# A change to a kernel

A Trainium2 kernel in raw Bass. Each change is traced through the code before it is run; then its result is given, and at the end why.

## The inputs

From the reference program:

~~~python
D_MODEL = 1024
BATCH = 1
SEQ = 512
DEPTH = 2
DEC_BATCH = 8
DEC_SEQ = 8
PAST_LEN = 2048
PAGE_SIZE = 128
N_MIXERS = 2
N_MLA_LAYERS = (DEPTH + 1) // 2
N_MLSTM_LAYERS = DEPTH // 2
MLA_HEADS = 16
MLA_NOPE = 64
MLA_ROPE = 32
MLA_V = 64
Q_RANK = 384
KV_RANK = 256
MLA_IN = Q_RANK + KV_RANK + MLA_ROPE
MLA_SCALE = (MLA_NOPE + MLA_ROPE) ** -0.5
ROPE_BASE = 10000.0
Q_BLOCK = 128
MLSTM_HEADS = 4
MLSTM_DK = 128
MLSTM_DV = 256
MLSTM_QK = MLSTM_HEADS * MLSTM_DK
MLSTM_HV = MLSTM_HEADS * MLSTM_DV
MLSTM_IN = 2 * MLSTM_QK + 2 * MLSTM_HV + 2 * MLSTM_HEADS
MLSTM_CHUNK = 64
GATE_CAP = 15.0
D_FF = 2816
PLE_DIM = 256
NORM_EPS = 1e-6
kernel_name = 'hybrid_mla_mlstm_macaron_step'
~~~

The reference program's inputs, by name, type and shape:

~~~text
x_prompt: float32 [1, 512, 1024]
x_sample: float32 [8, 8, 1024]
cache_ckv: float32 [1, 160, 128, 256]
cache_krope: float32 [1, 160, 128, 32]
state_C: float32 [1, 8, 4, 128, 256]
state_n: float32 [1, 8, 4, 128]
state_m: float32 [1, 8, 4]
page_table: int32 [8, 16]
p_prompt: float32 [2, 1, 512, 256]
p_sample: float32 [2, 8, 8, 256]
g_ffa: float32 [2, 1024]
w_ffa_in: float32 [2, 1024, 5632]
w_ffa_out: float32 [2, 2816, 1024]
g_mix: float32 [2, 1024]
g_ffb: float32 [2, 1024]
w_ffb_in: float32 [2, 1024, 5632]
w_ffb_out: float32 [2, 2816, 1024]
g_ple: float32 [2, 1024]
w_ple_gate: float32 [2, 1024, 1024]
w_ple_proj: float32 [2, 256, 1024]
w_mla_in: float32 [1, 1024, 672]
g_q_lat: float32 [1, 384]
g_kv_lat: float32 [1, 256]
w_uq: float32 [1, 384, 16, 96]
w_uk: float32 [1, 256, 16, 64]
w_uv: float32 [1, 256, 16, 64]
w_mla_out: float32 [1, 1024, 1024]
w_mlstm_in: float32 [1, 1024, 3080]
b_igate: float32 [1, 4]
b_fgate: float32 [1, 4]
g_mlstm_head: float32 [1, 1024]
w_mlstm_out: float32 [1, 1024, 1024]
g_final: float32 [1024]
~~~

## The kernel

This version passes the check below. Parts that the changes do not touch are left out, as marked.

~~~python
from contextlib import ExitStack
import numpy as np
import concourse.bass as bass
from concourse import mybir
ACT = mybir.ActivationFunctionType
ALU = mybir.AluOpType
AX = mybir.AxisListType
F32 = mybir.dt.float32
F32R = mybir.dt.float32r
BF16 = mybir.dt.bfloat16
P = 128
D = 1024
NC_D = D // P
FF = 2816
NC_F = FF // P
TP, TS = 512, 64
T = TP + TS
TA = 320
SPANS = (slice(0, TA), slice(TA, T))
NB, TB = 8, 8
NTT = 5
EPS = 1e-6
NH, NOPE, ROPE, VD = 16, 64, 32, 64
# ... lines 24 to 26 left out
LH, DK, DV = 4, 128, 256
# ... lines 28 to 62 left out
def hybrid_step(nc, ins, outs):
    I = ins
    with ExitStack() as ctx:
# ... lines 66 to 108 left out
        ps = nc.psum_tensor("ps", [P, 8, 512], F32)
        ps = ctx.enter_context(ps)
# ... lines 111 to 136 left out
        oTh = mu.put("oTh", [P, NC_D, T], F32R)
        oTl = mu.put("oTl", [P, NC_D, T], F32R)
        ckv = mu.put("ckv", [P, 2, T])
        krT = mu.put("krT", [P, T])
        QA = mu.put("QA", [P, 3, NB * TB * NH])
        wuv = mu.put("wuv", [P, 2, NH * VD])
# ... lines 143 to 149 left out
        S = mu2.put("S", [P, 2, KEYS + P - TS])
# ... lines 151 to 155 left out
        PT = mxx.put("PT", [P, 2, 1280])
        Vp = mxx.put("Vp", [P, 4, P])
        Kp = mxx.put("Kp", [P, 2, TP])
# ... lines 159 to 169 left out
        KO = [0, 4 * P, 7 * P, 9 * P]
# ... lines 171 to 177 left out
        pv_ready, ov_hi, ov_lo = sem("pv_ready"), sem("ov_hi"), sem("ov_lo")
# ... lines 179 to 188 left out
        def mla_loads(sp, load):
# ... lines 190 to 193 left out
            last = w[:, :, QR + KR - 64:QR + KR + ROPE]
            load(PM + 5, 0, lambda d: [(d[:, :, 0:96], last, 48),
                                       (d[:, :, 96:112], w[:, :, QR + KR + 16:QR + KR + 32], 32),
                                       (d[:, :, 112:128], w[:, :, QR + KR:QR + KR + 16], 32)])
            uq = I["w_uq"][0].rearrange("(c p) h d -> p c (h d)", p=P)
            uk = I["w_uk"][0].rearrange("(c p) h d -> p c (h d)", p=P)
            def head(k, i, first=False):
                h = i * 4 + k
                e = NOPE + ROPE
                def parts(d):
                    out = [(d[:, 0:3, 0:e], uq[:, :, bass.ds(h * e, e)], 32),
                           (d[:, 0:3, 96:112], uq[:, :, bass.ds(h * e + 80, 16)], 16 if k % 2 == 0 else 32),
                           (d[:, 0:3, 112:128], uq[:, :, bass.ds(h * e + 64, 16)], 16 if k % 2 == 0 else 48)]
                    if k % 2 == 0:
                        out.append((d[:, 3:5, :], uk[:, :, bass.ds(h * NOPE, P)], 48))
                    return out
                if not first and k % 2 == 0:
                    sp.wait_ge(panel_used, PH + k - 2 + i * 4)
                load(PH + k, i * 4, parts, free=first or k % 2 == 1)
            for k in range(4):
                head(k, 0, True)
            sp.wait_ge(panel_used, PM + 6)
            sp.wait_ge(u_ready, 22)
            sp.dma_start(wuv[:, :, :], I["w_uv"][0].rearrange("(c p) h d -> p c (h d)", p=P)).then_inc(wuv_ready, 16)
            def page_group(b, g, s):
                sp.wait_ge(wuv_ready, 32)
                for k in range(4):
                    page = sp.value_load(ptab[0:1, bass.ds(b * NPG + 4 * g + k, 1)], min_val=0,
                                         max_val=I["cache_ckv"].shape[1] - 1)
                    q = s * NPG + 4 * g + k
                    sp.dma_start(pages[:, q, 0:KR], I["cache_ckv"][0][bass.ds(page, 1), :, :].rearrange("a k r -> (a k) r")
                                 ).then_inc(pg[s * 4 + g], 16)
                    sp.dma_start(pages[:, q, KR:KR + ROPE],
                                 I["cache_krope"][0][bass.ds(page, 1), :, :].rearrange("a k r -> (a k) r")
                                 ).then_inc(pg[s * 4 + g], 16)
            sp.wait_ge(kr_ready, 1)
            for g in range(3):
                page_group(0, g, 0)
            with sp.Fori(1, 4) as i:
                for k in range(4):
                    head(k, i)
            sp.wait_ge(ct_taken, 2 * NTT)
            for j in range(NTT):
                n = P if j < 4 else TS
                a = outs["ckv_prompt"][0, 0, j * P:(j + 1) * P, :] if j < 4 else outs["ckv_sample"][0].rearrange("b t r -> (b t) r")
                b = outs["kr_prompt"][0, 0, j * P:(j + 1) * P, :] if j < 4 else outs["kr_sample"][0].rearrange("b t r -> (b t) r")
                sp.dma_start(a, ckt[0:n, j, 0:KR]).then_inc(stored, 16)
                sp.dma_start(b, ckt[0:n, j, KR:KR + ROPE]).then_inc(stored, 16)
            wo = I["w_mla_out"][0].rearrange("(c p) n -> p c n", p=P)
            for k in range(4):
# ... lines 244 to 250 stand in the diff
                    page_group(b, g, b)
            with sp.Fori(0, 3) as i:
                for s in range(2):
                    for g in range(4):
                        sp.wait_ge(spv, 5 * s + g + 1 + i * 10)
                        page_group(i * 2 + s + 2, g, s)
            for k in range(4, 8):
                load(PO + k, 0, lambda d: [(d, wo[:, :, k * P:(k + 1) * P], UNIT)])
        def mla_lowers(pool, lower, stage):
            for k in range(6):
                lower(PM + k, 0, 8)
            stage("mla_heads", [3] * 4, 4)
            def scale(b, db):
                pool.wait_ge(s_inv, b + 1 + db)
                pool.tensor_tensor(S[:, b % 2, 512:KEYS], S[:, b % 2, 512:KEYS],
                                   mx[:, b % 2, 7:8].to_broadcast([P, KEYS - 512]), ALU.mult).then_inc(sp_pool, 1)
            lower(PO, 0, 8)
            with pool.Fori(0, NB // 2) as i:
                scale(0, i * 2)
                scale(1, i * 2)
            for k in range(1, 8):
                lower(PO + k, 0, 8)
        def mla_acts(act, upper, root, square, norm):
            for k in range(6):
                upper(PM + 1 + k, 0, 8 if k < 5 else 3)
                if k == 0:
                    root(norm, D); norm += 1
                if k == 4:
                    root(norm, QR, rl); norm += 1
                    for c in range(3):
                        act.wait_ge(zq_ready, c + 1)
                        act.activation(cqh[:, c, :], zc[:, c, :], ACT.Copy).then_inc(cqh_act, 1)
            root(norm, KR, rl); norm += 1
            def softmax_exp(h, dyn, s, banks):
                for n in range(4):
                    act.wait_ge(nm_ready, 4 * h + max(n + 1, 2) + dyn * 4)
                    act.activation(PP[:, s, QT[n]:QT[n] + (n + 1) * P], banks[n], ACT.Exp, bias=st[:, s, n:n + 1],
                                   accum_out=st[:, s, 4 + n:5 + n]).then_inc(ex_ready, 1)
            with act.Fori(0, 4) as i:
                for j in (0, 1):
                    h = 2 * j
                    d4, d2 = i * 4, i * 2
                    upper(PH + 1 + h, i * 4, 3)
                    act.wait_ge(panel_used, PH + h + 1 + d4)
                    act.activation(Q[0:64, 0, :], slot(0)[0:64, :], ACT.Copy).then_inc(qn_taken, 1)
                    act.wait_ge(kv_ready, 3 * j + 1 + i * 6)
                    act.activation(Kp[0:64, 0, :], ps[0:64, 2, :], ACT.Copy).then_inc(k_taken, 1)
                    act.activation(Kp[0:64, 1, :], ps[64:128, 2, :], ACT.Copy).then_inc(k_taken, 1)
                    upper(PH + 2 + h, i * 4, 3 if j == 0 else 8)
                    act.wait_ge(panel_used, PH + h + 2 + d4)
                    act.activation(Q[0:64, 1, :], slot(0)[0:64, :], ACT.Copy).then_inc(qn_taken, 1)
                    for hh in (0, 1):
                        softmax_exp(h + hh, d4, hh, score_banks(hh))
# ... lines 304 to 314 stand in the diff
                act.activation(KT[0:ROPE, n % 2, 2, :], ps[0:ROPE, 2, :], ACT.Copy).then_inc(kt_act, 1)
            def step(b, db, first, last):
                if not last:
                    for g in range(5):
                        if g < 3:
                            kt_copy(4 * b + g + 1, db * 4)
                        if g == 4 and b < NB - 1:
                            kt_copy(4 * b + 4, db * 4)
                        act.wait_ge(mx_dve, 5 * b + g + 1 + db * 5)
                        n = 512 if g < 4 else TS
                        act.activation(S[:, b % 2, g * 512:g * 512 + n], ps[:, 3 + (5 * b + g) % 2, 0:n], ACT.Copy
                                       ).then_inc(s_act, 1)
                if not first:
                    act.wait_ge(spv, 5 * b + db * 5)
                    act.activation(QA[:, 0, bass.ds((b - 1 + db) * P, P)], ps[:, 6, 0:P], ACT.Copy).then_inc(o_act, 1)
                if not last:
                    act.wait_ge(snm, b + 1 + db)
                    act.wait_ge(s_act, 5 * b + 5 + db * 5)
                    act.activation(S[:, b % 2, 0:KEYS], S[:, b % 2, 0:KEYS], ACT.Exp, bias=mx[:, b % 2, 5:6],
                                   accum_out=mx[:, b % 2, 6:7]).then_inc(sex, 1)
            kt_copy(0, 0)
            step(0, 0, True, False)
            with act.Fori(0, 3) as i:
                step(1, i * 2, False, False)
                step(2, i * 2, False, False)
            step(7, 0, False, False)
            step(8, 0, False, True)
            for q in (0, 1):
                act.wait_ge(sv_ready, q + 1)
                for s in (0, 1):
                    rows = slice(64 * s, 64 * s + 64)
                    src = ps[rows, q, :].rearrange("p (j s t) -> p j s t", s=2, t=TS)[:, :, s, :]
                    act.activation(oTh[rows, 4 * q:4 * q + 4, TP:T], src, ACT.Copy).then_inc(sv_hi, 1)
            square("mla_out", 8)
            return norm
        def mla_dves(dve, v, link, rms, added):
            rms()
            cols = lambda c: gn[:, c:c + 1]
            link(dve.memset(krT[:, :], 0.0))
            link(dve.memset(acc[:, 0:T], 0.0))
            t0 = T0["mla_in"]
            a0 = AC["q"]
            link(dve.tensor_scalar(gql[:, 0:3], gn[:, GCOL["q"]:GCOL["q"] + 3], SCALE, None, ALU.mult))
            for k in range(6):
                dve.wait_ge(panel_used, PM + k + 1)
                dve.tensor_tensor(zc[:, k, :], slot(t0 + k), r[:, :], ALU.mult).then_inc(tile_taken, 1)
                dve.wait_ge(tile_taken, t0 + k + 1)
                if k == 3:
                    rms(rl)
                    link(dve.memset(acc[:, 0:T], 0.0))
                if k < 5:
# ... lines 366 to 372 left out
                if k == 4:
                    for c in range(3):
                        dve.wait_ge(cqh_act, c + 1)
                        dve.tensor_tensor(cql[:, c, :], zc[:, c, :], cqh[:, c, :].bitcast(F32), ALU.subtract).then_inc(cq_ready, 1)
# ... lines 377 to 383 left out
            for s in (0, 1):
                link(dve.tensor_copy(Kp[64:96, s, :], krT[64:96, 0:TP]))
            dve.tensor_copy(krS[0:ROPE, :], krT[64:96, TP:T]).then_inc(kr_ready, 1)
            for j in range(NTT):
                n = P if j < 4 else TS
                dve.wait_ge(ct_ready, j + 1)
                b = 2 + j % 2
                dve.tensor_copy(ckt[0:n, j, 0:KR], ps[0:n, b, 0:KR]).then_inc(ct_taken, 1)
                dve.tensor_copy(ckt[0:n, j, KR:KR + ROPE], ps[0:n, b, KR + 64:KR + 96]).then_inc(ct_taken, 1)
            dve.wait_ge(ct_taken, 2 * NTT)
            dve.memset(st[:, 0, 0:1], 0.0).then_inc(ov_lo, 1)
            def rope_query(h, hh, dh):
                dve.wait_ge(panel_used, PH + h + 1 + dh)
                link(dve.tensor_tensor(qtmp[64:96, :], slot(0)[96:128, :], rope[96:128, :], ALU.mult))
                link(dve.tensor_tensor(Q[64:96, hh, :], slot(0)[64:96, :], rope[64:96, :], ALU.mult))
                dve.tensor_tensor(Q[64:96, hh, :], Q[64:96, hh, :], qtmp[64:96, :], ALU.add).then_inc(qr_taken, 1)
                dve.wait_ge(qr_taken, h + 1 + dh)
                dst = QA[0:ROPE, 2, :].rearrange("p (t h) -> p t h", h=NH)[:, :, bass.ds(h + dh, 1)]
                link(dve.tensor_copy(dst, Q[64:96, hh, TP:T].rearrange("p (t a) -> p t a", a=1)))
            LP = 2 * 3 + 2
            c0 = v["chain"]
            with dve.Fori(0, 4) as i:
                v["dyn"] = i * (2 * LP)
                for j in (0, 1):
                    h, d4 = 2 * j, i * 4
                    assert v["chain"] == c0 + j * LP
                    rope_query(h, 0, d4)
                    dve.wait_ge(kv_ready, 3 * j + 2 + i * 6)
                    dve.tensor_copy(WT[0:64, 0, :], ps[0:64, 4, 0:KR]).then_inc(wt_taken, 1)
                    dve.tensor_copy(WT[0:64, 1, :], ps[64:128, 4, 0:KR]).then_inc(wt_taken, 1)
                    rope_query(h + 1, 1, d4)
                    for hh in (0, 1):
                        banks = score_banks(hh)
                        for n in range(4):
                            dve.wait_ge(sc_ready, 4 * (h + hh) + max(n + 1, 2) + d4 * 4)
                            dve.tensor_reduce(out=st[:, hh, n:n + 1], in_=banks[n], axis=AX.X, op=ALU.max,
                                              negate=True).then_inc(nm_ready, 1)
                    for hh in (0, 1):
                        dve.wait_ge(ex_ready, 4 * (h + hh) + 4 + d4 * 4)
                        link(dve.reciprocal(st[:, hh, 8:12], st[:, hh, 4:8]))
                        for n in range(4):
                            o = PP[:, hh, QT[n]:QT[n] + (n + 1) * P]
                            dve.tensor_scalar(o, o, st[:, hh, 8 + n:9 + n], None, ALU.mult).then_inc(pp_ready, 1)
                        if hh:
                            continue
                        dve.wait_ge(kv_ready, 3 * j + 3 + i * 6)
                        dve.tensor_copy(Vp[:, :, :].rearrange("p a d -> p (a d)"), ps[:, 1, :]).then_inc(v_taken, 1)
                        dve.wait_ge(qa_ready, j + 1 + i * 2)
                        for s in (0, 1):
                            dst = QA[:, 0:2, :].rearrange("p c (t h) -> p c t h", h=NH)[:, :, :, bass.ds(h + s + d4, 1)]
                            src = ps[:, 4, 256 + 128 * s:384 + 128 * s].rearrange("p (c t a) -> p c t a", c=2, a=1)
                            dve.tensor_copy(dst, src).then_inc(qa_taken, 1)
                    for hh in (0, 1):
                        dve.wait_ge(tr_ready, h + hh + 1 + d4)
# ... lines 438 to 451 stand in the diff
            def kt_copy(n, dn):
                dve.wait_ge(kt_ready, n + 1 + dn)
                dve.tensor_copy(KT[:, n % 2, 1, :], ps[:, 1, :]).then_inc(kt_dve, 1)
            def pts_copy(n, dn, g):
                dve.wait_ge(pts_ready, n + 1 + dn)
                if g < 4:
                    dve.tensor_copy(PTs[:, n % 2, :], ps[:, 5, :]).then_inc(pts_taken, 1)
                else:
                    dve.tensor_copy(PTs[0:TS, n % 2, 0:P], ps[0:TS, 5, 0:P]).then_inc(pts_taken, 1)
            def ahead(b, db):
                link(dve.tensor_copy(QAb[:, b % 2, 0:2, :], QA[:, 0:2, bass.ds((b + db) * P, P)]))
                dve.tensor_copy(QAb[0:ROPE, b % 2, 2, :], QA[0:ROPE, 2, bass.ds((b + db) * P, P)]).then_inc(qab_ready, 1)
            def step(b, db, first, last):
                if not last:
                    kt_copy(4 * b + 1, db * 4)
                for g in range(5):
                    if not last and 0 < g < 3:
                        kt_copy(4 * b + g + 1, db * 4)
                    if not last and g == 4 and b < NB - 1:
                        kt_copy(4 * b + 4, db * 4)
                    if not first and g:
                        pts_copy(5 * (b - 1) + g, db * 5, g)
                    if not last:
                        dve.wait_ge(ss_sc, 5 * b + g + 1 + db * 5)
                        n = 512 if g < 4 else TS
                        dve.reduce_max(mx[:, b % 2, g:g + 1], ps[:, 3 + (5 * b + g) % 2, 0:n], AX.X).then_inc(mx_dve, 1)
                    if not first and g == 0:
                        pts_copy(5 * (b - 1) + g, db * 5, g)
                if not first:
                    dve.wait_ge(spv, 5 * b + db * 5)
                    dve.tensor_copy(QA[:, 1, bass.ds((b - 1 + db) * P, P)], ps[:, 7, 0:P]).then_inc(o_dve, 1)
                if not last:
                    dve.wait_ge(mx_dve, 5 * b + 5 + db * 5)
                    dve.tensor_reduce(out=mx[:, b % 2, 5:6], in_=mx[:, b % 2, 0:5], axis=AX.X, op=ALU.max,
                                      negate=True).then_inc(snm, 1)
                    if b < NB - 1:
                        ahead(b + 1, db)
                    dve.wait_ge(sex, b + 1 + db)
                    dve.reciprocal(mx[:, b % 2, 7:8], mx[:, b % 2, 6:7]).then_inc(s_inv, 1)
                    dve.wait_ge(s_inv, b + 1 + db)
                    dve.tensor_scalar(S[:, b % 2, 0:512], S[:, b % 2, 0:512], mx[:, b % 2, 7:8], None, ALU.mult).then_inc(sp_ready, 1)
            ahead(0, 0)
            kt_copy(0, 0)
            link(dve.memset(S[:, :, KEYS:KEYS + P - TS], 0.0))
            step(0, 0, True, False)
            c0 = v["chain"]
            with dve.Fori(0, 3) as i:
                v["dyn"] = i * 2
                step(1, i * 2, False, False)
                step(2, i * 2, False, False)
            assert v["chain"] == c0 + 2
            v["chain"], v["dyn"] = c0 + 6, 0
            step(7, 0, False, False)
            step(8, 0, False, True)
            for q in (0, 1):
                for s in (0, 1):
                    rows = slice(64 * s, 64 * s + 64)
                    dve.wait_ge(sv_hi, 2 * q + s + 1)
                    src = ps[rows, q, :].rearrange("p (j s t) -> p j s t", s=2, t=TS)[:, :, s, :]
# ... lines 511 to 517 stand in the diff
        def mla_pes(pe, v, products, sums, tiles, xgh, xgl):
            mm, tr = nc.tensor.matmul, nc.tensor.transpose
            hooks = {5: {6: lambda: sums(2)}}
            for k in range(6):
                pe.wait_ge(tile_taken, T0["mla_in"] + k - 1)
                products(PM + k, 0, 8, xgh, xgl, slot(T0["mla_in"] + k),
                         waits=(lambda n: pe.wait_ge(xg_ready, XG["mix0"] + n + 1)) if k == 0 else None, at=hooks.get(k))
                if k in (0, 3):
                    sums(8 if k == 0 else 3)
            pe.wait_ge(ckv_ready, 2)
            pe.wait_ge(tile_taken, T0["mla_in"] + 6)
            for j in range(NTT):
                n = P if j < 4 else TS
                b = 2 + j % 2
                if j >= 2:
                    pe.wait_ge(ct_taken, 2 * j - 2)
                for c in range(3):
                    src = ckv[:, c, j * P:j * P + n] if c < 2 else krT[:, j * P:j * P + n]
                    ins = tr(ps[0:n, b, c * P:(c + 1) * P], src, ident)
                ins.then_inc(ct_ready, 1)
            pe.wait_ge(cq_ready, 3)
            pe.wait_ge(wuv_ready, 32)
            pe.wait_ge(ov_lo, 1)
            with pe.Fori(0, 4) as i:
                for j in (0, 1):
                    h, d4, d2 = 2 * j, i * 4, i * 2
                    def query(hh):
                        products(PH + h + hh, d4, 3, lambda n: cqh[:, n, :], lambda n: cql[:, n, :], slot(0))
                    query(0)
                    rw = raw[:, (PH + h + 0) % RAW, :, :]
                    for c in range(2):
                        ins = mm(ps[:, 2, :], rw[:, 3 + c, :], ckv[:, c, 0:TP], start=c == 0, stop=c == 1)
                    ins.then_inc(kv_ready, 1)
                    for c in range(2):
                        ins = tr(ps[:, 4, c * P:(c + 1) * P], rw[:, 3 + c, :], ident)
                    ins.then_inc(kv_ready, 1)
                    pe.wait_ge(qn_taken, h + 1 + d4)
                    pe.wait_ge(qr_taken, h + 1 + d4)
                    query(1)
                    def scores(hh):
                        banks = score_banks(hh)
                        pe.wait_ge(qn_taken, h + hh + 1 + d4)
                        pe.wait_ge(qr_taken, h + hh + 1 + d4)
                        pe.wait_ge(k_taken, 2 * j + 2 + i * 4)
                        for n in range(4):
# ... lines 563 to 569 stand in the diff
                        for c in range(2):
                            ins = mm(ps[:, 1, kt * P:(kt + 1) * P], ckv[:, c, kt * P:(kt + 1) * P],
                                     wuv[:, c, bass.ds((d2 + j) * P, P)], start=c == 0, stop=c == 1)
                    ins.then_inc(kv_ready, 1)
                    pe.wait_ge(wt_taken, 2 * j + 2 + i * 4)
                    pe.wait_ge(qn_taken, h + 2 + d4)
                    for s in (0, 1):
                        for c in (0, 1):
                            ins = mm(ps[:, 4, 256 + 128 * s + 64 * c:320 + 128 * s + 64 * c],
                                     WT[0:64, s, c * P:(c + 1) * P], Q[0:64, s, TP:T], start=True, stop=True)
                    ins.then_inc(qa_ready, 1)
                    for hh in (0, 1):
                        pe.wait_ge(pp_ready, 4 * (h + hh) + 4 + d4 * 4)
                        bank = pt_banks[hh]
                        where = [ps[:, bank[0], :], ps[:, bank[1], :], ps[:, bank[2], :], ps[:, bank[2], 256:512]]
                        for kt in range(4):
                            for n in range(kt, 4):
                                ins = tr(where[kt][:, (n - kt) * P:(n - kt + 1) * P],
                                         PP[:, hh, QT[n] + kt * P:QT[n] + (kt + 1) * P], ident)
                        ins.then_inc(tr_ready, 1)
                        if hh == 0:
                            continue
                        pe.wait_ge(v_taken, j + 1 + d2)
                        pe.wait_ge(qa_taken, 2 * j + 2 + i * 4)
# ... lines 594 to 604 stand in the diff
                pe.wait_ge(pg[s * 4 + g], 128 * (b // 2 + 1) + (db // 2 if isinstance(db, int) else db) * 64)
                if n:
                    pe.wait_ge(kt_act, n + db * 4)
                    pe.wait_ge(kt_dve, n + db * 4)
                for k in range(4):
                    for c in range(3):
                        w = P if c < 2 else ROPE
                        ins = tr(ps[0:w, c, k * P:(k + 1) * P], pages[:, s * NPG + 4 * g + k, c * P:c * P + w], ident)
                ins.then_inc(kt_ready, 1)
            def scores_s(b, db, g):
                m = 5 * b + g
                bank = ps[:, 3 + m % 2, :]
                s = b % 2
                if g == 0:
                    pe.wait_ge(qab_ready, b + 1 + db)
                if m >= 2:
                    pe.wait_ge(s_act, m - 1 + db * 5)
                    pe.wait_ge(mx_dve, m - 1 + db * 5)
                if g < 4:
                    pe.wait_ge(kt_act, 4 * b + g + 1 + db * 4)
                    pe.wait_ge(kt_dve, 4 * b + g + 1 + db * 4)
                    for c in range(3):
                        w = P if c < 2 else ROPE
                        ins = mm(bank, QAb[0:w, s, c, :], KT[0:w, g % 2, c, :], start=c == 0, stop=c == 2)
                else:
                    mm(bank[:, 0:TS], QAb[:, s, 0, :], ckv[:, 0, TP:T], start=True, stop=False)
                    mm(bank[:, 0:TS], QAb[:, s, 1, :], ckv[:, 1, TP:T], start=False, stop=False)
                    mm(bank[:, 0:TS], QAb[0:ROPE, s, 2, :], krS[0:ROPE, :], start=False, stop=False)
                    ins = mm(bank[:, 0:TS], idb, cb[:, bass.ds(B_SAMPLE + (b + db) * TS, TS)], start=False, stop=True)
                ins.then_inc(ss_sc, 1)
            def probs_t(b, db, g):
                n, s = 5 * (b - 1) + g, (b - 1) % 2
                if g == 0:
                    pe.wait_ge(sp_ready, b + db)
                if g == 1:
                    pe.wait_ge(sp_pool, b + db)
                if n:
                    pe.wait_ge(pts_taken, n + db * 5)
                if g < 4:
                    for k in range(4):
                        ins = tr(ps[:, 5, k * P:(k + 1) * P], S[:, s, g * 512 + k * P:g * 512 + (k + 1) * P], ident)
                else:
                    ins = tr(ps[:, 5, 0:P], S[:, s, 2048:2048 + P], ident)
                ins.then_inc(pts_ready, 1)
            def out_s(b, db, g):
                n, s = 5 * (b - 1) + g, (b - 1) % 2
                pe.wait_ge(pts_taken, n + 1 + db * 5)
                if g == 0 and b > 1:
                    pe.wait_ge(o_act, b - 1 + db)
                    pe.wait_ge(o_dve, b - 1 + db)
                if g < 4:
                    for k in range(4):
                        for c in (0, 1):
                            ins = mm(ps[:, 6 + c, 0:P], pages[:, s * NPG + 4 * g + k, c * P:(c + 1) * P],
                                     PTs[:, n % 2, k * P:(k + 1) * P], start=g == 0 and k == 0, stop=False)
                else:
                    for c in (0, 1):
                        ins = mm(ps[:, 6 + c, 0:P], ckt[0:TS, 4, c * P:(c + 1) * P], PTs[0:TS, n % 2, 0:P],
# ... lines 663 to 692 left out
            lat = QA[:, 0:2, :].rearrange("p c (t h) -> p c t h", h=NH)
            for q in (0, 1):
                for h in range(8 * q, 8 * q + 8):
                    for c in (0, 1):
                        ins = mm(ps[:, q, (h % 8) * TS:(h % 8 + 1) * TS], wuv[:, c, (h // 2) * P:(h // 2 + 1) * P],
# ... lines 698 to 700 left out
            tiles("mla_out", 8, 1, lambda n: oTh[:, n, :], lambda n: oTl[:, n, :], 2, 4)
# ... lines 702 to 709 left out
        kt = lu.put("kt", [P, NTT, LH, DK])
# ... lines 711 to 764 left out
        def mlstm_loads(sp, load):
# ... lines 766 to 769 left out
            with sp.Fori(0, 4) as i:
                for k in range(4):
                    load(IP + k, i * 4, lambda d: [(d, w[:, :, bass.ds((i * 4 + k) * P, P)], UNIT)])
# ... lines 773 to 775 left out
            with nc.allow_non_contiguous_dma(reason="four stabilisers a row"):
                sp.wait_ge(m_ready, 1)
                sp.dma_start(outs["m_prompt"][0].rearrange("b h -> h b"), RD[0:LH, TP - 1:TP]).then_inc(stored, 16)
                sp.dma_start(outs["m_sample"][0].rearrange("b h -> h b"),
                             RD[0:LH, TP:T].rearrange("h (b t) -> h b t", t=TB)[:, :, TB - 1]).then_inc(stored, 16)
# ... lines 781 to 801 left out
        def mlstm_lowers(pool, lower, stage):
# ... lines 803 to 807 left out
            for h in range(LH):
# ... lines 809 to 814 left out
                for c in (2 * h, 2 * h + 1):
                    pool.wait_ge(l_hi, c + 1)
                    pool.tensor_tensor(gTl[:, c, :], so[:, c, :], gTh[:, c, :].bitcast(F32),
                                       ALU.subtract).then_inc(l_lo, 1)
            for k in range(2, 8):
                lower(LO + k, 0, 8)
        def mlstm_acts(act, upper, root, square, norm):
# ... lines 822 to 845 left out
            def decays(h):
# ... lines 847 to 850 left out
                for s in range(NTT):
# ... lines 852 to 854 left out
                    if s < 3:
                        ins = act.activation(Dm[:, SO[s] + P:SO[s + 1]], ps[:, B0, (s + 1) * P:TP], ACT.Exp, bias=bias, scale=-1.0)
                    ins.then_inc(l_D, 1)
            def weighted_keys(h):
                if h:
                    act.wait_ge(l_cp, h)
                for s in range(4):
                    ins = act.activation(kw[:, s, :], kt[:, s, h, :], ACT.Copy, scale=wC[:, 4 * s + h:4 * s + h + 1])
# ... lines 863 to 873 left out
            for h in range(LH):
# ... lines 875 to 888 left out
                for c in (0, 1):
                    act.wait_ge(l_out, 4 * h + 2 * c + 2)
                    act.activation(gTh[:, 2 * h + c, :], so[:, 2 * h + c, :], ACT.Copy).then_inc(l_hi, 1)
# ... lines 892 to 894 left out
        def mlstm_dves(dve, v, link, rms, added):
# ... lines 896 to 903 left out
            L = slice(0, LH)
            rows = lambda t: t[0:LH, 0:TP]
            segs = lambda t: t[0:LH, TP:T].rearrange("h (b t) -> h b t", t=TB)
# ... lines 907 to 922 left out
            def by_tokens(e):
# ... lines 924 to 926 left out
                if e < 4:
                    dst, dst_s = kt[:, 0:4, e, :], kt[0:TS, 4, e, :]
# ... lines 929 to 933 left out
            for t in range(16):
# ... lines 935 to 939 left out
                if t == 1:
                    dve.wait_ge(g_act, 3)
                    link(dve.tensor_scalar(RD[L, :], RD[L, :], 1.0, None, ALU.subtract))
# ... lines 943 to 948 left out
                if t == 3:
                    link(dve.scalar_tensor_tensor(out=RA[L, :], in0=RA[L, :], scalar=CAP, in1=RC[L, :],
                                                  op0=ALU.mult, op1=ALU.subtract))
# ... lines 952 to 957 left out
                    link(dve.tensor_tensor(RE[L, TS:2 * TS].rearrange("h (b t) -> h b t", t=TB), mb, segs(RB), ALU.subtract))
                    dve.tensor_tensor(RE[L, 2 * TS:2 * TS + NB].rearrange("h (b a) -> h b a", a=1),
                                      m0[0:LH, :].rearrange("h (b a) -> h b a", a=1), end, ALU.subtract).then_inc(g_dve, 1)
                if t >= 5:
                    by_tokens(t - 5)
                if t == 6:
# ... lines 964 to 972 left out
                    link(dve.tensor_tensor(wC[:, 0:16].rearrange("p (s h) -> p s h", h=LH),
                                           cols[:, 0:16].rearrange("p (s h) -> p s h", h=LH), mt_, ALU.subtract))
                    dve.tensor_tensor(wC[0:TS, 16:20], cols[0:TS, 16:20], cols[0:TS, 40:44], ALU.subtract).then_inc(wc_in, 1)
# ... lines 976 to 983 left out
            def stabilisers(h):
# ... lines 985 to 987 left out
                dve.tensor_tensor(Md[:, 0:TP].rearrange("p (s t) -> p s t", s=4),
                                  ps[:, B0, :].rearrange("p (s t) -> p s t", s=4), tri, ALU.add)
                dve.tensor_tensor(Md[0:TS, TP:T], ps[0:TS, B1, 0:TS], cf[0:TS, C_STRI:C_STRI + TS], ALU.add).then_inc(l_md, 1)
# ... lines 991 to 997 left out
            def inputs_of(h):
                dve.wait_ge(l_dec, h + 1)
                link(dve.tensor_tensor(diag, qk[:, 2 * h, TP:T].rearrange("p (b t) -> p b t", t=TB),
                                       dec[:, h % 2, 0:TS].rearrange("p (b t) -> p b t", t=TB), ALU.mult))
                ks = kt[0:TS, 4, h, :].rearrange("p (a d) -> p a d", a=1).to_broadcast([TS, NB, DK])
# ... lines 1003 to 1021 left out
            for h in range(LH):
# ... lines 1023 to 1064 left out
                for c in (0, 1):
                    gcol = gn[:, GCOL["head"] + 2 * h + c:GCOL["head"] + 2 * h + c + 1]
                    for part in (0, 1):
                        dve.wait_ge(l_turn, 3 * h + (1, 2, 3, 3)[2 * c + part])
                        src, t = (ps[:, (B5, B1)[c], :], slice(0, TP)) if part == 0 else \
                            (ps[:, B0, c * TS:(c + 1) * TS], slice(TP, T))
# ... lines 1071 to 1081 left out
        def mlstm_pes(pe, v, products, sums, tiles, xgh, xgl):
            mm, tr = nc.tensor.matmul, nc.tensor.transpose
# ... lines 1084 to 1086 left out
            def columns():
# ... lines 1088 to 1095 left out
                for h in range(LH):
                    mm(ps[:, 5, 300 + h:301 + h], cf[0:LH, C_SEL + h * P:C_SEL + (h + 1) * P], RB[0:LH, TP - 1:TP],
# ... lines 1098 to 1100 left out
            def by_tokens(e):
# ... lines 1102 to 1110 left out
                tr(ps[0:TS, b + 1, 0:P], src[:, TP:T], ident).then_inc(kv_t, 1)
# ... lines 1112 to 1117 left out
            def stabilisers(h):
# ... lines 1119 to 1124 left out
                mm(ps[:, B0, :], sel, RB[0:LH, 0:TP], start=True, stop=True)
                mm(ps[:, B1, 0:TS], sel, RB[0:LH, TP:T], start=True, stop=True)
                mm(ps[:, B1, TS:2 * TS + NB], sel, RE[0:LH, TS:2 * TS + NB], start=True, stop=True).then_inc(l_gb, 1)
            def scores(h):
# ... lines 1129 to 1133 left out
                for s in (0, 1, 4, 2, 3):
                    if s == 4:
                        mm(ps[0:TS, B3, 384:384 + TS], k[:, TP:T], q[:, TP:T], start=True, stop=True).then_inc(l_S, 1)
                        continue
                    bank, o = [(B2, 0), (B3, 0), (B4, 0), (B4, 256)][s]
                    mm(ps[:, bank, o:o + TP - s * P], k[:, s * P:(s + 1) * P], q[:, s * P:TP],
                       start=True, stop=True).then_inc(l_S, 1)
            def numerators(h, j):
# ... lines 1142 to 1150 left out
                for s in range(j + 1):
                    ins = mm(ps[:, (B5, B1, B5, B1)[j], 0:DV + 1], w[:, SO[s] + (j - s) * P:SO[s] + (j - s + 1) * P],
                             Vt[:, s, h, :], start=s == 0, stop=s == j)
                ins.then_inc(l_num, 1)
            def sample_numerators(h):
# ... lines 1156 to 1159 left out
                mm(out, SD[h % 2][0:TS, 1280:1280 + TS], Vt[0:TS, 4, h, :], start=True, stop=False)
                for b in range(NB):
                    ins = mm(out, qdm[:, b * TS:(b + 1) * TS], Cb[:, b, :], start=False, stop=b == NB - 1)
                ins.then_inc(l_num, 1)
            def states(h, b):
                if b >= 3:
                    pe.wait_ge(l_cn, NB * h + b - 2)
                mm(ps[:, (B2, B3, B4)[b % 3], 0:DV + 1], kwb[0:TS, b, :], Vt[0:TS, 4, h, :], start=True, stop=True).then_inc(l_cs, 1)
            def prompt_state(h):
                pe.wait_ge(l_kw, h + 1)
                pe.wait_ge(l_nu, 5 * h + 5)
                for s in range(4):
                    ins = mm(ps[:, B5, 0:DV + 1], kw[:, s, :], Vt[:, s, h, :], start=s == 0, stop=s == 3)
# ... lines 1173 to 1232 left out
        def _(sp):
# ... lines 1234 to 1239 left out
            def ffn_in(name, w):
                v = w.rearrange("(c p) n -> p c n", p=P)
                p0 = P0[name]
                def pair(i, k, dyn, free=True):
                    for half_ in (0, 1):
                        col = half_ * FF + (i * 2 + k) * P
                        load(p0 + 2 * k + half_, dyn, lambda d: [(d, v[:, :, bass.ds(col, P)], UNIT)], free)
# ... lines 1247 to 1252 left out
            def ffn_out(name, w):
                v = w.rearrange("(c p) n -> p c n", p=P)
                with sp.Fori(0, NC_D // 2) as i:
                    for k in (0, 1):
                        for q, (a, b) in enumerate(FF_PARTS):
                            load(P0[name] + 4 * k + q, i * 8,
                                 lambda d: [(d[:, 0:b - a, :], v[:, a:b, bass.ds((i * 2 + k) * P, P)], UNIT)])
            def ple(l):
# ... lines 1261 to 1263 left out
                def gate(p, c, dyn):
                    load(p, dyn, lambda d: [(d, g[:, :, bass.ds(c * P, P)], UNIT)])
                def proj(p, c, dyn):
                    load(p, dyn, lambda d: [(d[:, 0:2, :], w[:, :, bass.ds(c * P, P)], UNIT)])
# ... lines 1268 to 1294 left out
        def _(pool):
            def lower(p, dyn, n, place=None):
                hi, lo = place or (whi[:, p % SPLIT, :, :], wlo[:, p % SPLIT, :, :])
                pool.wait_ge(whi_ready, p - 7 + dyn)
                pool.tensor_tensor(lo[:, 0:n, :], raw[:, p % RAW, 0:n, :], hi[:, 0:n, :].bitcast(F32),
                                   ALU.subtract).then_inc(wlo_ready, 1)
# ... lines 1301 to 1321 left out
        def _(act):
# ... lines 1323 to 1327 left out
            def upper(p, dyn, n, place=None, back=1):
# ... lines 1329 to 1331 left out
                act.activation(hi[:, 0:n, :], raw[:, p % RAW, 0:n, :], ACT.Copy).then_inc(whi_ready, 1)
# ... lines 1333 to 1361 left out
            for c in range(NC_D):
                act.wait_ge(x_turned, c + 1)
                act.activation(x[:, c, :], flat(4 + 2 * (c % 2), T), ACT.Copy).then_inc(x_taken, 1)
# ... lines 1365 to 1371 left out
            for l in (0, 1):
# ... lines 1373 to 1383 left out
                def sigmoid(c, t, dyn):
                    act.wait_ge(tile_taken, t + 1 + dyn)
                    gc = sg[:, bass.ds(c, 1), :]
# ... lines 1387 to 1405 left out
                for c in range(NC_D if l == 0 else 0):
                    act.wait_ge(panel_used, p0 + 14)
                    act.wait_ge(acc_done, AC["ffa1"] + c + 1)
                    act.activation(xh[:, c, :], x[:, c, :], ACT.Copy,
# ... lines 1410 to 1416 left out
            for j in range(NTT):
                n = P if j < 4 else TS
                act.wait_ge(yt_ready, j + 1 if j < 4 else 9)
                act.activation(xin[0:n, j, 0:512], ps[0:n, 2 * j % 8, :], ACT.Copy, scale=rc[0:n, j:j + 1]).then_inc(y_act, 1)
        @block.vector
        def _(dve):
# ... lines 1423 to 1436 left out
            def lower_split(xf, c, name):
                hc = xh[:, bass.ds(c, 1), :].rearrange("p a t -> p (a t)")
                lc = xl[:, bass.ds(c, 1), :].rearrange("p a t -> p (a t)")
                dve.scalar_tensor_tensor(out=lc, in0=xf, scalar=gn[:, bass.ds(c + GCOL[name], 1)], in1=hc.bitcast(F32),
                                         op0=ALU.mult, op1=ALU.subtract).then_inc(xg_ready, 1)
            def after_x(xf, c, name, dyn, k, cdyn, cl):
                hc = xh[:, bass.ds(c, 1), :].rearrange("p a t -> p (a t)")
                dve.tensor_scalar(hc, xf, gn[:, bass.ds(c + GCOL[name], 1)], None, ALU.mult).then_inc(chain, 1)
# ... lines 1445 to 1449 left out
            def chunks(t0, name, tiles_ready, update):
# ... lines 1451 to 1453 left out
                with dve.Fori(0, NC_D // 2) as i:
                    for k in (0, 1):
                        c = i * 2 + k
                        tiles_ready(i, k)
                        xf = x[:, bass.ds(c, 1), :].rearrange("p a t -> p (a t)")
# ... lines 1459 to 1462 left out
            def ffn_in(name, ubase):
                p0, t0 = P0[name], T0[name]
                c0 = v["chain"]
                with dve.Fori(0, NC_F // 2) as i:
                    for k in (0, 1):
# ... lines 1468 to 1476 left out
                        hj = uh[:, bass.ds(j, 1), :].rearrange("p a t -> p (a t)")
                        lj = ul[:, bass.ds(j, 1), :].rearrange("p a t -> p (a t)")
                        dve.tensor_copy(hj, ub[:, :]).then_inc(chain, 1)
                        dve.wait_ge(chain, cl + 2 + i * 4)
                        dve.tensor_tensor(lj, ub[:, :], hj.bitcast(F32), ALU.subtract).then_inc(u_ready, 1)
# ... lines 1482 to 1495 left out
            def ple(l, nxt):
# ... lines 1497 to 1499 left out
                def gate(c, p, t, dyn):
                    dve.wait_ge(panel_used, p + 1 + dyn)
                    gc = sg[:, bass.ds(c, 1), :].rearrange("p a t -> p (a t)")
                    dve.tensor_tensor(gc, slot(t), r[:, :], ALU.mult).then_inc(tile_taken, 1)
                def proj(c, k, kdyn, p, t, dyn, cl, cdyn):
                    dve.wait_ge(panel_used, p + 1 + dyn)
                    dve.wait_ge(sg_ready, 8 * l + k + 1 + kdyn)
                    gc = sg[:, bass.ds(c, 1), :].rearrange("p a t -> p (a t)")
                    xf = x[:, bass.ds(c, 1), :].rearrange("p a t -> p (a t)")
# ... lines 1509 to 1512 left out
                    if l == 1:
                        yc = yT[:, bass.ds(c, 1), :].rearrange("p a t -> p (a t)")
                        dve.tensor_scalar(yc, xf, gn[:, bass.ds(c + GCOL[nxt], 1)], None, ALU.mult).then_inc(y_ready, 1)
# ... lines 1516 to 1522 left out
                for c in (0, 1):
# ... lines 1524 to 1526 left out
                    dve.tensor_tensor(ptl[:, c, :], flat(b, T), pth[:, c, :].bitcast(F32),
                                      ALU.subtract).then_inc(tile_taken, 1)
# ... lines 1529 to 1543 left out
            for c in range(NC_D):
# ... lines 1545 to 1548 left out
                dve.scalar_tensor_tensor(out=xl[:, c, :], in0=x[:, c, :], scalar=g, in1=xh[:, c, :].bitcast(F32),
                                         op0=ALU.mult, op1=ALU.subtract).then_inc(xg_ready, 1)
# ... lines 1551 to 1575 left out
        def _(pe):
            mm = nc.tensor.matmul
            v = {"norm": 0, "acc": 0}
            def products(p, dyn, n_chunks, mh, ml, out, first=True, last=True, waits=None, at=None, place=None):
# ... lines 1580 to 1582 left out
                for n in range(n_chunks):
# ... lines 1584 to 1588 left out
                    for t in SPANS:
                        mm(out[:, t], hi[:, n, :], xh_n[:, t], start=first and n == 0, stop=False)
                    for t in SPANS:
                        mm(out[:, t], hi[:, n, :], xl_n[:, t], start=False, stop=False)
                    end = last and n == n_chunks - 1
                    for t in SPANS:
                        ins = mm(out[:, t], lo[:, n, :], xh_n[:, t], start=False, stop=end)
                ins.then_inc(panel_used, 1)
            def sums(n_acc):
# ... lines 1598 to 1601 left out
                mm(ps[:, 4, :], every, acc[:, 0:512], start=True, stop=True)
                mm(ps[:, 5, 0:T - 512], every, acc[:, 512:T], start=True, stop=True).then_inc(ss_ready, 1)
            def sums_by_tokens():
                v["norm"] += 1
                pe.wait_ge(acc_done, v["acc"] + 8)
                for j in range(NTT):
                    ins = mm(ps[:, 5, 100 + j:101 + j], acc[:, j * P:(j + 1) * P], ones[:, 0:1], start=True, stop=True)
# ... lines 1609 to 1709 left out
def constants():
# ... lines 1711 to 1715 left out
    pos = np.concatenate([np.arange(TP), np.tile(_PAST + np.arange(TB), NB)]).astype(np.float32)
# ... lines 1717 to 1733 left out
    t = np.arange(P) // NH
# ... lines 1735 to 1738 left out
def layout(inputs):
    a = {n: np.ascontiguousarray(inputs[n]) for n in _INS}
    g = np.asarray
    rows = [g(inputs["g_ffa"])[0], g(inputs["g_mix"])[0], g(inputs["g_ffb"])[0], g(inputs["g_ple"])[0],
            g(inputs["g_ffa"])[1], g(inputs["g_mix"])[1], g(inputs["g_ffb"])[1], g(inputs["g_ple"])[1],
            g(inputs["g_final"]), g(inputs["g_mlstm_head"])[0], g(inputs["g_q_lat"])[0], g(inputs["g_kv_lat"])[0]]
    a["gains"] = np.ascontiguousarray(np.concatenate([r.reshape(-1, P) for r in rows]).T)
# ... lines 1746 to 1751 left out
    arrays, ins, outs = {}, {}, {}
    for name, a in layout(inputs).items():
        arrays[f"in_{name}"] = a
        ins[name] = nc.dram_tensor(f"in_{name}", a.shape, mybir.dt.from_np(a.dtype), kind="ExternalInput").ap()
# ... lines 1756 to 1760 left out
~~~

## The check

Each version is built for the chip and then run in the instruction-level simulator with its race detector on. The run must end, and the outputs must be finite and agree with the reference within bounds. A version can fail by a data race, a semaphore race, a deadlock, NaN or inf, wrong values, a read of memory that it has not written, or a refusal by the build. The simulator fills memory that was never written with NaN and refuses most reads of bytes that still belong to an earlier tile.

## Change 1, to the kernel above

~~~diff
--- before.py
+++ after.py
@@ -244,7 +244,7 @@
                 if k % 2 == 0:
                     sp.wait_ge(panel_used, PO + k - 2)
                 load(PO + k, 0, lambda d: [(d, wo[:, :, k * P:(k + 1) * P], UNIT)])
-            sp.wait_ge(pv_ready, NH)
+            sp.wait_ge(pv_ready, NH // 2)
             sp.wait_ge(qa_taken, 2 * NH // 2)
             for b in range(2):
                 for g in range(3 if b == 0 else 0, 4):
@@ -304,11 +304,9 @@
                     for hh in (0, 1):
                         act.wait_ge(tr_ready, h + hh + 1 + d4)
                         act.activation(PT[:, hh, 0:512], ps[:, pt_banks[hh][0], :], ACT.Copy).then_inc(tr_act, 1)
-                    for hh in (0, 1):
-                        act.wait_ge(pv_ready, h + hh + 1 + d4)
-                        rows = slice(64 * hh, 64 * hh + 64)
-                        act.activation(oTh[rows, bass.ds(i * 2 + j, 1), 0:TP].rearrange("p a t -> p (a t)"),
-                                       ps[rows, pv_bank[hh], :], ACT.Copy).then_inc(ov_hi, 1)
+                    act.wait_ge(pv_ready, j + 1 + d2)
+                    act.activation(oTh[:, bass.ds(i * 2 + j, 1), 0:TP].rearrange("p a t -> p (a t)"),
+                                   ps[:, pv_bank, :], ACT.Copy).then_inc(ov_hi, 1)
             def kt_copy(n, dn):
                 act.wait_ge(kt_ready, n + 1 + dn)
                 act.activation(KT[:, n % 2, 0, :], ps[:, 0, :], ACT.Copy)
@@ -438,14 +436,11 @@
                         b = pt_banks[hh]
                         dve.tensor_copy(PT[:, hh, KO[1]:KO[2]], ps[:, b[1], 0:384]).then_inc(tr_dve, 1)
                         dve.tensor_copy(PT[:, hh, KO[2]:1280], ps[:, b[2], 0:384]).then_inc(tr_dve, 1)
-                    for hh in (0, 1):
-                        dve.wait_ge(ov_hi, h + hh + 1 + d4)
-                        rows = slice(64 * hh, 64 * hh + 64)
-                        jj = i * 2 + j
-                        dve.tensor_tensor(oTl[rows, bass.ds(jj, 1), 0:TP].rearrange("p a t -> p (a t)"),
-                                          ps[rows, pv_bank[hh], :],
-                                          oTh[rows, bass.ds(jj, 1), 0:TP].rearrange("p a t -> p (a t)").bitcast(F32),
-                                          ALU.subtract).then_inc(ov_lo, 1)
+                    dve.wait_ge(ov_hi, j + 1 + i * 2)
+                    jj = i * 2 + j
+                    dve.tensor_tensor(oTl[:, bass.ds(jj, 1), 0:TP].rearrange("p a t -> p (a t)"), ps[:, pv_bank, :],
+                                      oTh[:, bass.ds(jj, 1), 0:TP].rearrange("p a t -> p (a t)").bitcast(F32),
+                                      ALU.subtract).then_inc(ov_lo, 1)
             assert v["chain"] == c0 + 2 * LP
             v["chain"] = c0 + 8 * LP
             v["dyn"] = 0
@@ -511,7 +506,7 @@
                     dve.tensor_tensor(oTl[rows, 4 * q:4 * q + 4, TP:T], src,
                                       oTh[rows, 4 * q:4 * q + 4, TP:T].bitcast(F32), ALU.subtract).then_inc(sv_lo, 1)
             added("mla_out", "ffb0")
-        pt_banks, pv_bank = [(7, 5, 6), (0, 2, 3)], [6, 7]
+        pt_banks, pv_bank = [(7, 5, 6), (0, 2, 3)], 4
         def score_banks(hh):
             a, b, c = (5, 6, 7) if hh == 0 else (2, 3, 0)
             return [ps[:, c, 0:P], ps[:, c, P:3 * P], ps[:, b, 0:3 * P], ps[:, a, :]]
@@ -563,7 +558,7 @@
                             mm(banks[n], Q[0:96, hh, n * P:(n + 1) * P], Kp[0:96, hh, 0:(n + 1) * P], start=True, stop=False)
                             mm(banks[n][:, n * P:(n + 1) * P], idb, cb[:, B_CAUSAL:B_CAUSAL + P], start=False,
                                stop=True).then_inc(sc_ready, 1)
-                    pe.wait_ge(ov_lo, h + 1 + d4)
+                    pe.wait_ge(ov_lo, j + 1 + d2)
                     scores(0)
                     scores(1)
                     for kt in range(4):
@@ -594,11 +589,12 @@
                         for s in (0, 1):
                             pe.wait_ge(tr_act, h + s + 1 + d4)
                             pe.wait_ge(tr_dve, 2 * (h + s) + 2 + d4 * 2)
-                            for kt in range(4):
-                                ins = mm(ps[:, pv_bank[s], kt * P:512], Vp[:, kt, :], PT[:, s, KO[kt]:KO[kt] + (4 - kt) * P],
-                                         start=kt == 0, stop=kt == 3)
-                            ins.then_inc(pv_ready, 1)
-            pe.wait_ge(ov_lo, NH + 1)
+                        for kt in range(4):
+                            for s in (0, 1):
+                                ins = mm(ps[64 * s:64 * s + 64, pv_bank, kt * P:512], Vp[:, kt, 64 * s:64 * s + 64],
+                                         PT[:, s, KO[kt]:KO[kt] + (4 - kt) * P], start=kt == 0, stop=kt == 3)
+                        ins.then_inc(pv_ready, 1)
+            pe.wait_ge(ov_lo, NH // 2 + 1)
             def pages_t(b, db, g):
                 n = 4 * b + g
                 s = b % 2
~~~

### Trace

**Step 1. The hunks in order.**
- SP: `pv_ready` target before the second page groups goes from `NH` (16) to `NH // 2` (8).
- ACT: two half-height copies from banks 6 and 7 into `oTh` become one 128-partition copy from `ps[:, pv_bank, :]`. It waits on `pv_ready` at `j + 1 + d2` and increments `ov_hi` once.
- DVE: the two half-height subtractions into `oTl` become one, reading the same bank. It waits on `ov_hi` at `j + 1 + i * 2` and increments `ov_lo` once.
- `pv_bank` goes from `[6, 7]` to `4`.
- PE: the wait before `scores(0)` becomes `ov_lo >= j + 1 + d2`.
- PE: the PV products write `ps[64 * s:64 * s + 64, 4, kt * P:512]` with 64 columns of `Vp`, kt outer and s inner. There is one `pv_ready` increment per pair, and the tail wait becomes `NH // 2 + 1`.

**Step 2. Semaphore counts.** The loop makes 4 trips of two pairs, so 8 pairs.
- `pv_ready` gains 1 per pair and ends at 8. ACT asks for 1 (i=0, j=0), 2 (i=0, j=1), 5 (i=2, j=0) and 8 (i=3, j=1).
- SP asks for 8, the final value.
- `ov_hi` ends at 8, and DVE asks for the same sequence.
- `ov_lo` starts with 1 from `dve.memset(st[:, 0, 0:1], 0.0).then_inc(ov_lo, 1)`, so after pair m it is m+1. PE asks for 1 at the first pair, 2 at the second and 8 at the last, meaning all earlier pairs have been subtracted. The tail asks for 9 = 8 + 1.

Every printed count agrees, and no wait exceeds what can be reached.

**Step 3. Are the new PV products legal and right?** `Vp[:, kt, 64*s:64*s+64]` is a stationary operand of 128 partitions by 64 columns. The moving operand is `PT[:, s, ...]`, of width (4-kt)*128: 512, 384, 256, 128. The output has 64 partitions starting at 0 or 64, and at most 512 fp32 columns, one bank. Head h of the pair takes V columns 0 to 63 and head h+1 takes 64 to 127, matching the rows the old code picked out.

**Step 4. Do the two groups open together in bank 4 spoil each other's sums?** The order is kt=0 s=0 (start), kt=0 s=1 (start), then kt=1, and so on. The Trainium skill's PSUM page says a starting matmul clears written-bits over the bank on the 32-partition quadrants it writes, and that groups in different quadrants are independent. Here s=0 owns quadrants 0 and 1, and s=1 owns 2 and 3. The kt=0 product covers all 512 columns, so later kt add onto written data. The sums come out right.

**Step 5. Column tiles in one bank.** Both products use all 128 rows, so they are different column tiles of the same row span. The PSUM page warns about different row tiles writing one bank; different column tiles on disjoint partitions are permitted. No conflict here.

**Step 6. What else held bank 4 before PV in the same pair?** The weight transposes fill `ps[:, 4, 0:256]`, which DVE copies to `WT` with two `wt_taken` increments. PE waits `wt_taken >= 2 * j + 2 + i * 4` before the qa products. Those fill columns 256 to 511, DVE reads them with two `qa_taken` increments, and PE waits `qa_taken >= 2 * j + 2 + i * 4` before PV. For i=0, j=0 both targets are 2, reached only after both reads. The old contents of bank 4 are drained before PV overwrites it.

**Step 7. Are the new readers ordered after PV?** The single increment sits on the last matmul, kt=3 s=1. The TensorE page says matmuls complete in program order, so `pv_ready` covers both halves. ACT then increments `ov_hi`, and only then does DVE read the same bank, so those two never share it at once.

**Step 8. Who next writes bank 4, and does it wait for those readers?** Take i=0. After PV of pair 0, PE increments `pv_ready` to 1 and enters j=1. Its instructions in order are:
- `query(0)`: products for `PH + 2` into `slot(0)`;
- `mm(ps[:, 2, :], ...)` for both c, incrementing `kv_ready`;
- `tr(ps[:, 4, c * P:(c + 1) * P], rw[:, 3 + c, :], ident)` for c = 0, 1, that is bank 4, columns 0 to 255, all partitions;
- only then `pe.wait_ge(qn_taken, 3)`, `pe.wait_ge(qr_taken, 3)` and `query(1)`;
- only then `pe.wait_ge(ov_lo, 2)` and the scores.

The wait for pair 0's evacuation therefore comes after the transposes into bank 4. In the old layout the same wait was enough because banks 6 and 7 were next written by scores. With PV in bank 4 the first overwriter is the transpose.

**Step 9. Does anything earlier order it indirectly?** `qn_taken` at 3 would follow ACT's pair-0 copy in ACT's queue, but PE waits on it after the transposes. `query(0)` needs the split weights of `PH + 2`. ACT makes the high half with `upper(PH + 2 + h, ...)` at h=0, ahead of `softmax_exp` in pair 0 and far ahead of its `pv_ready` wait. Pool's low half follows `whi_ready`, and `cqh` and `cql` were finished before the loop. SP's loads in this loop wait on `panel_used`, never on `ov_hi` or `ov_lo`. The opening lines of `products` are left out; the printed producers of its operands lie before the evacuation.

The other PE waits before this point (`tr_act`, `tr_dve`, `v_taken`, `qa_taken` among them) all precede PV itself. So pair 0's ACT read and DVE read of bank 4 columns 0 to 255 have no edge to pair 1's transposes.

**Step 10. Does it recur?** At i=1, j=0 the transposes write bank 4 before `ov_lo >= 3`, with pair 1's result possibly unread. `PH + 4`'s upper half was made by the j=1 call before its softmax, so the gap is the same. Up to i=3, j=1 each of the seven later pairs repeats it. The last PV is covered by `pe.wait_ge(ov_lo, NH // 2 + 1)`.

**Step 11. Would the run time hide it?** `query(0)` is 3 chunks by 3 passes by 2 spans, 18 matmuls, so the two short reads may often finish first and the values may be right. Duration is not an order, though: the PSUM page calls for semaphore guarding by bank and quadrant, and the same bytes are concerned here.

**Step 12. Weighing.** Counts, PV operands, accumulation bits and the drain before PV all close. The unordered pair is PE's `tr(ps[:, 4, ...])` of the next pair against ACT's copy and DVE's subtraction from `ps[:, pv_bank, :]`. Wrong values would be a consequence only on a slow schedule, whereas the missing edge exists on every schedule. The forecast is a data race on PSUM bank 4, first met at the second pair.

Verdict before the run: it fails with a data race (chance of passing: 6 in 100).

### Result

The version failed with a data race.

~~~text
PsumBankConflict: PSUM bank conflict (core 0): PE WRITE(ps) and the earlier Activation READ(ps) both use PSUM bank 4, partitions 0-31, and nothing orders them: the earlier instruction is Activation instruction #153 and engine PE is only synchronized with Activation instructions through #152.
Prior Instruction I-3308 : ACT Activation out=[dt.float32r@oTh_80_set:R[Activation_tmp_3306][[4608, 128], [1, 512]]] in=[dt.float32@ps_set+2048:[[4096, 128], [1, 512]], 0, 1, 0] func=ActivationFunctionType.Copy  update:S[ov_hi]++1
Current Instruction I-8185 :  PE Matmult out=[dt.float32@ps_set+2048:[[4096, 128], [1, 128]]] in=[dt.float32@cf_56_set:[[1424, 128], [1, 128]], dt.float32@raw_50_set+384:[[4096, 128], [1, 128]]] start_tensor_calc=True stop_tensor_calc=True is_transpose=True tile_size=(128, 128) tile_position=(0, 0) 
~~~

## Trying a fix

Step 8 names this fault: Activation #153 (I-3308), updating `ov_hi`, reads bank 4 unordered before the PE transpose I-8185 from `raw`. The repair puts `ov_lo >= j + 1 + d2` before the transposes; its DVE increment follows `ov_hi`, so it covers both readers. Keeping `pv_bank = 4` preserves the merge.

~~~diff
--- before.py
+++ after.py
@@ -544,4 +544,5 @@
                         ins = mm(ps[:, 2, :], rw[:, 3 + c, :], ckv[:, c, 0:TP], start=c == 0, stop=c == 1)
                     ins.then_inc(kv_ready, 1)
+                    pe.wait_ge(ov_lo, j + 1 + d2)
                     for c in range(2):
                         ins = tr(ps[:, 4, c * P:(c + 1) * P], rw[:, 3 + c, :], ident)
@@ -559,5 +560,4 @@
                             mm(banks[n][:, n * P:(n + 1) * P], idb, cb[:, B_CAUSAL:B_CAUSAL + P], start=False,
                                stop=True).then_inc(sc_ready, 1)
-                    pe.wait_ge(ov_lo, j + 1 + d2)
                     scores(0)
                     scores(1)
~~~

Before pair m, counted from 0, the moved wait asks for m + 1: the memset's one plus m subtractions. Those subtractions depend only on earlier pairs' PE work, so no cycle arises. The scores stay behind the same wait, and the tail still asks for 9. No memory is added. The remaining risk is a second fault, in the half-height products or after the loop, that the first one hid; the printed lines show none. Chance of passing: 91 in 100.

The patched version passed the check.

In the simulator the run confirms that the moved wait orders both readers of bank 4 before the next pair's transposes; the patched version was not run on a chip. The patch cures the fault and keeps the whole merge. It gives up the overlap of those transposes with the previous pair's evacuation; `query(0)` and the bank 2 products may still overlap it. `query(1)` loses none: its waits on `qn_taken` and `qr_taken` already stood behind that evacuation in ACT's and DVE's queues. The printed lines show no further place to mend.

## Why change 1 failed

The deciding rule is the PSUM page's: guard PSUM by bank and quadrant, since the hardware neither arbitrates nor stalls. Before the change the results lay in banks 6 and 7, whose next in-loop writer in the printed lines is `scores`, already behind the `ov_lo` wait.

On a chip an overlap would raise `PSUM_COLLISION` and spoil the ACT read; without overlap in time the transpose could still overwrite unread data (not run).

The trace in hindsight. Steps 8 and 9 decided it, and both hold: the transposes stood before the wait for the evacuation, and nothing earlier covered the readers.

The first result settles step 9's doubt over the left-out opening of `products`: nothing there orders PE after the Activation read. It does not print which trip was met; the second pair is likely. The patched version's pass bears out steps 2 to 4, since those counts and the two interleaved groups stand in it unchanged, for the simulator only. No second fault showed.

To carry over. When a result moves to another PSUM bank, find that bank's next writer, in the same trip or a later one, and check that the wait for the result's readers stands before that writer, not merely before the old bank's.
